# A change to a kernel

A Trainium2 kernel in Tile. Each change is traced through the code before it is run; then its result is given, and at the end why.

## The inputs

From the reference program:

~~~python
D_MODEL = 1024
BATCH = 1
SEQ = 128
DEPTH = 2
DEC_BATCH = 1
DEC_SEQ = 1024
PAST_LEN = 128
GRID_W = 64
EPS = 1e-6
D_CONV = 512
CONV_K = 31
NA_HEADS = 8
HEAD_DIM = 64
D_ATT = NA_HEADS * HEAD_DIM
NA_ROWS = 8
NA_COLS = 16
NA_QCB = 16
NA_KCB = NA_QCB + NA_COLS
ATT_SCALE = HEAD_DIM ** -0.5
Q_BLOCK = 128
D_IN_EVEN = 3 * D_CONV + 4 * D_ATT
SPLITS_EVEN = (D_CONV, 2 * D_CONV, 3 * D_CONV, 3 * D_CONV + D_ATT, 3 * D_CONV + 2 * D_ATT, 3 * D_CONV + 3 * D_ATT)
D_POOL = D_MODEL
POOL_WINDOWS = (2, 4, 8, 16)
POOL_GROUPS = 4
POOL_GD = D_POOL // POOL_GROUPS
kernel_name = 'hybrid_conv_natten_pool_diffusion_step'
_drawn_inputs = setup_inputs
def setup_inputs(seed: int = 0) -> dict:
    key = jax.random.key(seed)
    ks = jax.random.split(key, 32)
    def nrm(k, shape, s):
        return jax.random.normal(k, shape, jnp.float32) * s
    d = D_MODEL
    return {
        'x_prompt': nrm(ks[0], (BATCH, SEQ, d), 1.0),
        'x_sample': nrm(ks[1], (DEC_BATCH, DEC_SEQ, d), 1.0),
        'cache_k_0': nrm(ks[2], (DEC_BATCH, PAST_LEN, NA_HEADS, HEAD_DIM), 1.0),
        'cache_v_0': nrm(ks[3], (DEC_BATCH, PAST_LEN, NA_HEADS, HEAD_DIM), 1.0),
        'c': nrm(ks[4], (DEC_BATCH, d), 1.0),
        'c_ctx': nrm(ks[5], (d,), 1.0),
        'norm_g_0': 1.0 + nrm(ks[6], (d,), 0.02),
        'w_ada_0': nrm(ks[7], (d, 3 * d), 0.5 * d ** -0.5),
        'b_ada_0': nrm(ks[8], (3 * d,), 0.02),
        'w_in_0': nrm(ks[9], (d, D_IN_EVEN), d ** -0.5),
        'conv_w_0': nrm(ks[10], (CONV_K, D_CONV), CONV_K ** -0.5),
        'conv_b_0': nrm(ks[11], (D_CONV,), 0.01),
        'conv_ln_g_0': 1.0 + nrm(ks[12], (D_CONV,), 0.02),
        'conv_ln_b_0': nrm(ks[13], (D_CONV,), 0.01),
        'q_norm_0': 1.0 + nrm(ks[14], (HEAD_DIM,), 0.02),
        'k_norm_0': 1.0 + nrm(ks[15], (HEAD_DIM,), 0.02),
        'rpb_0': nrm(ks[16], (NA_HEADS, 2 * NA_ROWS - 1, 2 * NA_COLS - 1), 0.1),
        'w_out_0': nrm(ks[17], (D_CONV + D_ATT, d), (D_CONV + D_ATT) ** -0.5),
        'norm_g_1': 1.0 + nrm(ks[18], (d,), 0.02),
        'w_ada_1': nrm(ks[19], (d, 3 * d), 0.5 * d ** -0.5),
        'b_ada_1': nrm(ks[20], (3 * d,), 0.02),
        'w_in_1': nrm(ks[21], (d, 2 * D_POOL), d ** -0.5),
        'pool_w_1': nrm(ks[22], (POOL_GROUPS, POOL_GD, POOL_GD), POOL_GD ** -0.5),
        'pool_scale_1': 1.0 + nrm(ks[23], (D_POOL,), 0.02),
        'w_out_1': nrm(ks[24], (D_POOL, d), D_POOL ** -0.5),
    }
def setup_inputs(seed=0):
    import zlib
    import numpy as np
    out = dict(_drawn_inputs(seed))
    spreads = {}
    factors = {'cache_k_0': 7.048,
     'cache_v_0': 5.5,
     'norm_g_0': 2.836,
     'conv_b_0': 8.0,
     'conv_ln_g_0': 8.0,
     'conv_ln_b_0': 38.186,
     'q_norm_0': 8.0,
     'k_norm_0': 3.024,
     'rpb_0': 200.0,
     'norm_g_1': 8.0,
     'b_ada_1': 4.28,
     'pool_scale_1': 68.002}
    for name, (base, spread) in spreads.items():
        noise = np.random.default_rng([zlib.crc32(name.encode()), seed]).standard_normal(out[name].shape)
        drawn = base * np.exp(spread * noise) if base else spread * noise
        out[name] = jnp.asarray(drawn.astype(out[name].dtype))
    for name, factor in factors.items():
        out[name] = (out[name] * factor).astype(out[name].dtype)
    return out
~~~

## The kernel

This version passes the check below. Parts that the changes do not touch are left out, as marked.

~~~python
from collections import deque
from contextlib import ExitStack
import numpy as np
import concourse.bass as bass
import concourse.tile as tile
from concourse import mybir
from concourse.masks import make_identity
F32 = mybir.dt.float32
F32R = mybir.dt.float32r
AF = mybir.ActivationFunctionType
ALU = mybir.AluOpType
AX = mybir.AxisListType
P = 128
EPS = 1e-6
NEG = -1e30
D = 1024
G = 384
SLOT = 1536
WUNIT = 1024
V_C, V_CC, V_NG, V_BA, V_CB, V_LG, V_LB, V_PS, V_QN, V_KN = 0, 8, (16, 48), (24, 56), 80, 84, 88, 92, 100, 101
CB = (0, 8, 24, 32)
JT = (0, 1, 1, 2)
RS = ((0, 0, 0, 0, 0, 1, 2, 3), (4, 5, 6, 7, 8, 8, 8, 8))
DR0 = ((7, 6, 5, 4, 3, 3, 3, 3), (3, 3, 3, 3, 3, 2, 1, 0))
def body(tc, A, O):
    nc = tc.nc
    with ExitStack() as ctx:
        const = ctx.enter_context(tc.tile_pool(name="const", bufs=1))
        wp = ctx.enter_context(tc.tile_pool(name="wp", bufs=2))
        arena = ctx.enter_context(tc.tile_pool(name="arena", bufs=1))
        tmpp = ctx.enter_context(tc.tile_pool(name="tmpp", bufs=5))
        smp = ctx.enter_context(tc.tile_pool(name="smp", bufs=8))
        psp = ctx.enter_context(tc.tile_pool(name="psp", bufs=1, space=bass.MemoryType.PSUM))
        _body(tc, nc, A, O, const, wp, arena, tmpp, smp, psp)
def _body(tc, nc, A, O, const, wp, arena, tmpp, smp, psp):
    ve, se, gp, te, sy = nc.vector, nc.scalar, nc.gpsimd, nc.tensor, nc.sync
    uid = [0]
    def nm(s):
        uid[0] += 1
        return f"{s}_{uid[0]}"
    def slot(i, dtype=F32, name="s"):
        return arena.tile([P, SLOT], dtype, tag=f"S{i}", bufs=1, name=nm(name))
    def bank(tag):
        return psp.tile([P, 512], F32, tag=tag, bufs={"mm": 4, "tp": 2, "cv": 2}[tag], name=nm(tag))
    def tmp(name="t"):
        return tmpp.tile([P, 512], F32, tag="t", name=nm(name))
    def small(n=16, name="sm"):
        t = smp.tile([P, 16], F32, tag="sm", name=nm(name))
        return t[:, :n]
    def gr_tile(dtype=F32):
        return const.tile([P, 2048], dtype, tag="gr", name=nm("gr"))
    gr = gr_tile()
    def gtile(i):
        return gr[:, i * 512 : (i + 1) * 512]
    def f(ap):
        return ap.bitcast(F32)
    ident = const.tile([P, P], F32, name="ident")
    make_identity(nc, ident)
    mhalf = const.tile([P, 16], F32, name="mhalf")
    gp.memset(mhalf, -0.5)
    one = const.tile([P, 1], F32, name="one")
    gp.memset(one, 1.0)
    corr = {}
    for w in (2, 4, 8, 16):
        t = const.tile([P, w], F32, name=f"corr{w}")
# ... lines 66 to 71 left out
    for r0, src, n in (
        (V_C, A["c"][0], 8), (V_CC, A["c_ctx"], 8), (V_NG[0], A["norm_g_0"], 8), (V_BA[0], A["b_ada_0"], 24),
    ):
        (se if r0 == V_CC else sy).dma_start(rows[r0 : r0 + n, :P], src.rearrange("(r p) -> r p", p=P))
    XS = (12, 13, 14, 15, 17, 19, 20, 12, 13)
    def x_src(t):
        return A["x_prompt"][0] if t == 8 else A["x_sample"][0, t * P : (t + 1) * P, :]
    xt = {}
    def load_x(t):
        xt[t] = slot(XS[t], name="x")[:, :D]
        last["x"] = sy.dma_start(xt[t], x_src(t)).ins
    def rstd_of(ss, n, scale, width=1):
        r = small(width, "rstd")
        gp.tensor_scalar(r, ss, scale, EPS, ALU.mult, ALU.add)
        gp.tensor_tensor(r, r, mhalf[:, :width], ALU.pow)
        return r
    normal = set()
    def norm_x(t):
        if t in normal:
            return
        normal.add(t)
        if t not in xt:
            load_x(t)
        ss = small(1, "ss")
        se.activation(slot(18, name="junk")[:, :D], xt[t], AF.Square, accum_out=ss)
        r = rstd_of(ss, D, 1.0 / D)
        ve.tensor_scalar(xt[t], xt[t], r, None, ALU.mult)
    last = {}
# ... lines 100 to 102 left out
    V = const.tile([P, NV], F32, name="V")
    vps = bank("tp")
    te.transpose(out=vps[:, :NV0], in_=rows[:NV0, :P], identity=ident[:NV0, :NV0])
# ... lines 106 to 110 left out
    sc = const.tile([P, 8, 2], F32, name="sc")
    ve.tensor_scalar(sc.rearrange("p k c -> p c k"), cu.rearrange("p (c k) -> p c k", c=2), 0.5, None, ALU.mult)
    vq = const.tile([P, 12], F32, name="vq")
    qn8, lgh, lbh = vq[:, 0:1], vq[:, 1:5], vq[:, 5:9]
    kn = V[:, V_KN : V_KN + 1]
    convw = const.tile([P, 4, 32], F32, name="convw")
    rows2, cwn = tmp("rows2"), tmp("cwn")
    knb = const.tile([P, 64], F32, name="knb")
    late = [
        (rows2[r0 - NV0 : r0 - NV0 + n, :P], src.rearrange("(r p) -> r p", p=P))
        for r0, src, n in (
            (V_CB, A["conv_b_0"], 4), (V_NG[1], A["norm_g_1"], 8), (V_BA[1], A["b_ada_1"], 24),
            (V_LG, A["conv_ln_g_0"], 4), (V_LB, A["conv_ln_b_0"], 4), (V_PS, A["pool_scale_1"], 8),
        )
    ]
    for r0, src in ((V_QN, A["q_norm_0"]), (V_KN, A["k_norm_0"])):
# ... lines 127 to 132 left out
    def late_vectors():
        ps = bank("tp")
        te.transpose(out=ps[:, : NV - NV0], in_=rows2[: NV - NV0, :P], identity=ident[: NV - NV0, : NV - NV0])
        ve.tensor_copy(V[:, NV0:], ps[:, : NV - NV0])
        ve.tensor_scalar(qn8, V[:, V_QN : V_QN + 1], 0.125, None, ALU.mult)
        ve.tensor_scalar(lgh, V[:, V_LG : V_LG + 4], 0.5, None, ALU.mult)
        ve.tensor_scalar(lbh, V[:, V_LB : V_LB + 4], 0.5, None, ALU.mult)
        ps = bank("tp")
        for c in range(4):
            te.transpose(out=ps[:, c * 32 : c * 32 + 31], in_=cwn[:31, c * P : (c + 1) * P], identity=ident[:31, :31])
        ve.tensor_scalar(convw[:, :, :31], ps[:, :P].rearrange("p (c k) -> p c k", c=4)[:, :, :31], 0.5, None, ALU.mult)
    def split(raw, n=WUNIT):
        hi = wp.tile([P, WUNIT], F32R, tag="whi", bufs=4, name=nm("whi"))
        lo = wp.tile([P, WUNIT], F32R, tag="wlo", bufs=4, name=nm("wlo"))
        se.copy(hi[:, :n], raw[:, :n])
        ve.tensor_tensor(lo[:, :n], raw[:, :n], f(hi[:, :n]), ALU.subtract)
        return hi.rearrange("p (k c) -> p k c", c=256), lo.rearrange("p (k c) -> p k c", c=256)
    W0_AT = {1: ((0, 0),), 2: ((0, 1), (1, 0)), 3: ((1, 1),)}
    def load_raw0(c, u):
        wi = A["w_in_0"]
        mem = slot((18, 20)[c], name="raw")[:, :WUNIT] if u else None
        return load_raw([wi[:, c * P : (c + 1) * P], wi[:, 512 + c * P : 512 + (c + 1) * P]], (4 * u,), mem)[0]
    def load_raw(srcs, at=None, mem=None):
        raws = []
        nk = srcs[0].shape[0] // P if srcs else 0
        for k0 in at or range(0, nk, 4):
            n = min(4, nk - k0)
            raw = mem if mem is not None else wp.tile([P, WUNIT], F32, tag="raw", bufs=2, name=nm("raw"))
# ... lines 161 to 170 left out
    def wsl(units, part, k, c0, n):
        return units[k // 4][part][:, k % 4, c0 : c0 + n]
    def hsl(hs, part, k, g, a=0, n=G):
        return hs[g][k // 4][part][:, k % 4, a : a + n]
    def chain_ws(out, units, c0, hs, g, nk=8, ks=None):
        for k in ks or range(nk):
            for i, (a, b) in enumerate(((0, 0), (0, 1), (1, 0))):
                te.matmul(out, wsl(units, a, k, c0, P), hsl(hs, b, k, g), start=(k == 0 and i == 0), stop=(k == nk - 1 and i == 2))
    def chain_tok(out, units, hs, t):
        g, a = t // 3, (t % 3) * P
        for k in range(8):
            for i, (p, q) in enumerate(((0, 0), (0, 1), (1, 0))):
                te.matmul(out, hsl(hs, p, k, g, a, P), wsl(units, q, k, 0, 256), start=(k == 0 and i == 0), stop=(k == 7 and i == 2))
    streams, owed = [], [0.0]
    def bg(ns):
        owed[0] += ns
        i = 0
        while owed[0] > 0 and i < len(streams):
            v = next(streams[i], 0)
            if v == 0:
                del streams[i]
            elif v is None:
                i += 1
            else:
                owed[0] -= v
        owed[0] = min(owed[0], 0.0)
    def bg_until(cond):
        while streams and not cond():
            if next(streams[0], 0) == 0:
                del streams[0]
    paq, pad_ = deque(), [0.0]
    def dma_later(dst, src):
        with tc.issue_after(last["x"]):
            last["d"] = sy.dma_start(dst, src)
    def pa(ns):
        pad_[0] += ns
        while paq and pad_[0] > 0:
            cost, fn = paq.popleft()
            fn()
            pad_[0] -= cost
        if not paq:
            pad_[0] = 0.0
    SH = [const.tile([P, 8, 2], F32, name=f"SH{l}") for l in range(2)]
    SC = [const.tile([P, 8, 2], F32, name=f"SC{l}") for l in range(2)]
    gsc = [tc.dram_tile([2, D], F32, name=f"gsc{l}") for l in range(2)]
    def fin_shift(l, dst, src, k0, n):
        b = V[:, V_BA[l] + k0 : V_BA[l] + k0 + n].unsqueeze(2).broadcast_to([P, n, 2])
        ve.tensor_tensor(dst[:, k0 : k0 + n, :], src, b, ALU.add)
    def fin_scale(l, dst, src, k0, n):
        b = V[:, V_BA[l] + 8 + k0 : V_BA[l] + 8 + k0 + n].unsqueeze(2).broadcast_to([P, n, 2])
        g = V[:, V_NG[l] + k0 : V_NG[l] + k0 + n].unsqueeze(2).broadcast_to([P, n, 2])
        ve.tensor_tensor(dst[:, k0 : k0 + n, :], src, b, ALU.add)
        ve.scalar_tensor_tensor(dst[:, k0 : k0 + n, :], dst[:, k0 : k0 + n, :], 1.0, g, ALU.add, ALU.mult)
    WAS = (0, 1, 2, 3, 4, 5, 6, 7, 8, 9, 10, 11, 16, 21, 22, 23)
    ads = [const.tile([P, P], F32, name=f"ads{i}") for i in range(2)]
# ... lines 226 to 229 left out
    X_AT = {3: (3,)}
# ... lines 231 to 236 left out
        for kh in range(2):
# ... lines 238 to 258 left out
        te.transpose(out=adt[:, :98], in_=t[:98, :], identity=ident[:98, :98])
# ... lines 260 to 265 left out
        def __init__(self, ids):
            self.ids, self.i, self.j = ids, 0, 0
            self.t = None
        def w(self):
            self.i += 1
            return slot(self.ids[self.i % 2], name="wad")[:, :D].rearrange("p (k c) -> p k c", c=256)
        def acc(self):
            if self.t is None:
                self.t = [slot(i, name="ada") for i in self.ids[2:]]
            self.j += 1
            return self.t[0][:, (self.j % 2) * 512 : (self.j % 2 + 1) * 512]
        def prod(self, k):
            return self.t[1][:, (k % 2) * 512 : (k % 2 + 1) * 512]
    class TmpMem(SlotMem):
        nk = 2
        def w(self):
            return tmp("wad").rearrange("p (k c) -> p k c", c=256)
        def acc(self):
            self.j += 1
            return gtile(2 + self.j % 2)
        def prod(self, k):
            return gtile(k % 2)
    def ada_block(l, col, fin, mem):
        src = A[f"w_ada_{l}"]
        st = {}
# ... lines 291 to 303 left out
        def end():
            fin(st["acc"])
# ... lines 306 to 310 left out
    def ada_last():
        paq.append((0.0, ada_end.pop()))
    def pa_drain():
        while paq:
            paq.popleft()[1]()
    def cols_fin(l, fin, dst, k0):
        def fn(acc):
            b = bank("tp")
            t = ads[k0 // 2 % 2]
            rows4 = [(32 * (2 * i + c), acc[:, c * 256 + i * P : c * 256 + (i + 1) * P]) for i in range(2) for c in range(2)]
            for r, a in rows4:
                te.matmul(b[r : r + 1, :P], one, a, start=True, stop=True, tile_position=(0, r))
            for r, _ in rows4:
                ve.tensor_copy(t[r : r + 1, :], b[r : r + 1, :P])
            o = bank("tp")
            te.transpose(out=o[:, :97], in_=t[:97, :], identity=ident[:97, :97])
            fin(l, dst, o[:, :P].rearrange("p (i c r) -> p i c r", i=2, c=2)[:, :, :, 0], k0, 2)
        return fn
    def gate_fin(l, q, n):
        def fn(accs):
            b, r, r2 = bank("tp"), tmp("gr"), tmp("gb")
            sy.dma_start(r2[:33, :n], A[f"b_ada_{l}"][2 * D + q * n : 2 * D + (q + 1) * n].unsqueeze(0).broadcast_to([33, n]))
            ve.tensor_scalar(r2[:33, :n], r2[:33, :n], 0.5, None, ALU.mult)
            for c in range(2):
                te.matmul(b[32 * c : 32 * c + 1, :n], one, accs[c], start=True, stop=True, tile_position=(0, 32 * c))
            for c in range(2):
                p = slice(32 * c, 32 * c + 1)
                ve.scalar_tensor_tensor(r[p, :n], b[p, :n], 0.5, r2[p, :n], ALU.mult, ALU.add)
                sy.dma_start(gsc[l][c : c + 1, q * n : (q + 1) * n], r[p, :n])
        return fn
    def halves_fin(fin):
        return lambda acc: fin([acc[:, c * 256 : (c + 1) * 256] for c in range(2)])
# ... lines 343 to 362 left out
    def load_gates(l):
        gt = {}
        for c in range(2):
            for hf in range(2):
                gt[c, hf] = gtile(2 * c + hf)
                sy.dma_start(gt[c, hf], gsc[l][c : c + 1, hf * 512 : (hf + 1) * 512].broadcast_to([P, 512]))
        return gt
    def make_h(g, src, l, hs, then=None):
        for k in range(8):
            if then and k % 2 == 0:
# ... lines 373 to 385 left out
    def hslots(ids):
        return [
            tuple(slot(i, F32R, "h").rearrange("p (k t) -> p k t", t=G) for i in ids[2 * kh : 2 * kh + 2]) for kh in range(2)
        ]
    h0 = {}
    def make_h0(g, then=None):
        for t in range(3 * g, 3 * g + 3):
            norm_x(t)
        h0[g] = hslots(range(4 * g, 4 * g + 4))
        make_h(g, [xt[t] for t in range(3 * g, 3 * g + 3)], 0, h0, then)
    vs = tc.dram_tile([D, 512], F32, name="vscr")
    y0d = tc.dram_tile([9 * P, D], F32, name="y0scr")
    VP = const.tile([P, 512], F32, name="VP")
    US = (21, 22, 23)
    UW = 1198
    PIECES = {0: ((0, G, 0),), 1: ((G, G, 0),), 2: ((2 * G, 256, 0), (1024 + 15, P, 256))}
    zc, za, qkn = {}, {}, {}
    ut = {}
    def silu2(ps, out, n=G):
        th = tmp("th")
        se.activation(th[:, :n], ps, AF.Tanh, scale=0.5)
        ve.scalar_tensor_tensor(out, th[:, :n], 1.0, ps, ALU.add, ALU.mult)
    NPTS = (4, 10, 13, 14)
# ... lines 409 to 415 left out
        pr = z if k == 0 else gr[:, 1200 + (k % 2) * 400 : 1200 + (k % 2) * 400 + G]
# ... lines 417 to 424 left out
    def tap(c, g, k):
        u = ut[c]
        if k == NPTS[c]:
            accs[c, g] = bank("cv")
        z = zc[g][:, c, :]
        for off, n, o in PIECES[g]:
            src = u[:, off + k : off + k + n]
            acc = accs[c, g][:, o : o + n]
            zp = z[:, o : o + n]
            ve.scalar_tensor_tensor(
                zp if k == 30 else acc, src, convw[:, c, k : k + 1], zp if k == NPTS[c] else acc, ALU.mult, ALU.add
            )
# ... lines 437 to 454 left out
    def ln_stream():
        for g in range(3):
            for v in layer_norm(g):
                yield v
            normed.append(g)
    def layer_norm(g):
        st, bs = {}, []
        def stats_in(i):
            b = bank("tp")
            for c in range(4):
                te.transpose(out=b[:, c * P : (c + 1) * P], in_=zc[g][:, c, i * P : (i + 1) * P], identity=ident)
            bs.append(b)
        def stats(i):
            b = bs.pop(0)
            s6, mv = small(6, "bn"), small(2, "mv")
            ve.bn_stats(s6, b)
            ve.bn_aggr(mv, s6)
            r = rstd_of(mv[:, 1:2], 1, 1.0)
            mr = small(1, "mr")
            ve.tensor_scalar(mr, mv[:, 0:1], r, -1.0, ALU.mult, ALU.mult)
            y = gtile(i)
            se.activation(y, b, AF.Identity, bias=mr, scale=r)
            st[i] = y
        def act_in(c):
            b = bank("tp")
            for i in range(3):
                te.transpose(out=b[:, i * P : (i + 1) * P], in_=st[i][:, c * P : (c + 1) * P], identity=ident)
            bs.append(b)
        def act(c):
            b = bs.pop(0)
            x2 = tmp("x2")
            se.activation(x2[:, :G], b[:, :G], AF.Identity, bias=lbh[:, c : c + 1], scale=lgh[:, c : c + 1])
            th = tmp("th")
            se.activation(th[:, :G], x2[:, :G], AF.Tanh)
            ve.scalar_tensor_tensor(zc[g][:, c, :], th[:, :G], 1.0, x2[:, :G], ALU.add, ALU.mult)
# ... lines 490 to 521 left out
                    def then(k):
                        for w, pa_, pb_ in bs:
                            chain_ws(pa_[:, :G], w, 0, h0, g, ks=(k,))
                            chain_ws(pb_[:, :G], w, P, h0, g, ks=(k,))
# ... lines 526 to 541 left out
    def p_v(vb):
# ... lines 543 to 561 left out
        return fn
    def qk_at(t, pr):
        return qkn[t // 3, pr // 2][:, t % 3, (pr % 2) * 256 : (pr % 2) * 256 + 256]
    def p_qk(pr):
# ... lines 566 to 602 left out
    def p_gb(blk):
        def fn(W):
            if blk == 0:
                bg_until(lambda: len(done) >= 3)
                streams.append(ln_stream())
            for s in range(2):
                for g in range(3):
                    if g not in za:
                        za[g] = slot(21 + g, name="za").rearrange("p (k t) -> p k t", t=G)
                    b = bank("mm")
                    chain_ws(b[:, :G], W, s * P, h0, g)
                    silu2(b[:, :G], za[g][:, 2 * blk + s, :])
# ... lines 615 to 617 left out
    def p_ga(W0, W1):
        for g in range(3):
            for i in range(4):
                b = bank("mm")
                chain_ws(b[:, :G], (W0, W1)[i // 2], (i % 2) * P, h0, g)
                bg(1500)
                bg_until(lambda: len(normed) > g)
                t2 = tmp("t2")
                silu2(b[:, :G], t2[:, :G])
                z = zc[g][:, i, :]
                ve.tensor_tensor(z, z, t2[:, :G], ALU.mult)
            attention_ahead(g)
    TB = tc.dram_tile([16, 3, 8, 15, 32], F32, name="tbias")
    def bias_table():
        t = slot(16, name="neg")
        gp.memset(t[:, :1440], NEG)
        dma_later(TB.rearrange("a b c d e -> (a b) (c d e)"), t[:, :1440])
        rp = A["rpb_0"]
        cs = 3 * 8 * 15 * 32
        def fill(jt, cq, n, w0, dw, i0, di):
            dst = bass.AP(TB.tensor, TB.offset + cq * cs + jt * 3840 + w0, [[32, 120], [cs + dw, n], [1, 16]])
            src = bass.AP(rp.tensor, rp.offset + i0, [[31, 120], [di, n], [1, 16]])
            sy.dma_start(dst, src)
        fill(0, 0, 8, 0, 0, 15, -1)
        fill(0, 8, 8, 0, 1, 7, 0)
# ... lines 643 to 645 left out
    EX = tc.dram_tile([8, 16, 3, 8, 256], F32, name="texp")
    def bias_windows():
        for m in range(8):
            sy.dma_start(
                EX[m].rearrange("q j h k -> (q j h) k"),
                TB[:, :, :, 7 - m : 15 - m, :].rearrange("q j h r w -> (q j h) (r w)"),
            )
    hold = {}
    BS = ((0, 1), (8, 9))
    VS = (6, 7)
    QS = ((2, 3), (10, 11), (2, 3), (10, 11))
    KS = ((4, 5), (12, 14), (4, 5), (12, 14))
    KL = 16
    bias = {}
    def bias_init(hf):
        for e in range(2):
            bias[hf, e] = slot(BS[hf][e], name="bias").rearrange("p (j k) -> p j k", k=512)
            win = bias[hf, e][:, :, 128:512] if hf == 0 else bias[hf, e][:, :, 0:384]
            cx = bias[hf, e][:, :, 0:128] if hf == 0 else bias[hf, e][:, :, 384:512]
            (gp if hf else ve).memset(win, NEG)
            (gp if hf else ve).memset(cx, 0.0)
    def bias_load(pr, hf):
        runs = ((0, 5), (5, 6), (6, 7), (7, 8)) if hf == 0 else ((0, 1), (1, 2), (2, 3), (3, 4), (4, 8))
        for e in range(2):
            h = 2 * pr + e
            for a, b in runs:
                off = 128 + RS[0][a] * 32 if hf == 0 else (RS[1][a] - 4) * 32
                m = 7 - DR0[hf][a]
                sy.dma_start(
                    bias[hf, e][a * 16 : b * 16, :, off : off + 256],
                    EX[m : m + b - a, :, :, h, :].rearrange("m q j k -> (m q) j k"),
                )
    vwd = tc.dram_tile([4, 5, P, 512], F32, name="vwin")
    def ctx_v():
        flat = A["cache_v_0"][0].rearrange("m h d -> m (h d)")
        s = flat.rearrange("(r w) c -> r w c", r=4)
        for j in range(4):
            rot = CB[j] % 32
            if rot == 0:
                dma_later(vwd[j, 4], flat)
            else:
                d = vwd[j, 4].rearrange("(r w) c -> r w c", r=4)
                dma_later(d[:, : 32 - rot, :], s[:, rot:, :])
                dma_later(d[:, 32 - rot :, :], s[:, :rot, :])
    def v_windows():
        for j in range(4):
            sy.dma_start(
                vwd[j, 0:4].rearrange("x (r w) c -> (x r) (w c)", r=4),
                vs.rearrange("(g w) c -> g w c", w=64)[:, CB[j] : CB[j] + 32, :].rearrange("g w c -> g (w c)"),
            )
    def v_load(pr):
        vw = {}
        for jj in range(2):
            t = slot(VS[jj], name="vw")[:, :1280].rearrange("p (x c) -> p x c", c=P)
            sy.dma_start(t, vwd[2 * jj : 2 * jj + 2, :, :, pr * P : (pr + 1) * P].rearrange("j x m c -> m (j x) c"))
            for j in range(2):
                vw[2 * jj + j] = [t[:, 5 * j + x, :] for x in range(5)]
        return vw
    qkT = {}
    H = (slice(0, 64), slice(64, 128))
    def prep(pr):
        qs = [slot(i, F32R, "q")[:, :D] for i in QS[pr]]
        qc = tmp("qc")
        qp, ck = qc[:, 0 : 2 * P], qc[:, 2 * P : 3 * P]
        last["ck"] = sy.dma_start(ck, A["cache_k_0"][0].rearrange("m h d -> m (h d)")[:, pr * P : (pr + 1) * P]).ins
        banks = []
        for t0 in (0, 4, 8):
            b = bank("mm")
            for t in range(t0, min(9, t0 + 4)):
                o = b[:, (t - t0) * P : (t - t0 + 1) * P]
                if t < 8:
                    r = 2 * (t - t0)
                    o = b.rearrange("p (j r c) -> p r j c", j=4, c=16)[:, r : r + 2, :, :]
                te.transpose(out=o, in_=qk_at(t, pr)[:, 0:P], identity=ident)
            if t0 < 8:
                raw = tmp("qr")
                se.activation(raw, b, AF.Copy, scale=qn8)
                for e in range(2):
                    a = qs[e][H[e], t0 * P : t0 * P + 512]
                    gp.tensor_scalar(a, raw[H[e]], 1.0, 0.0, ALU.mult, ALU.add)
                    ve.tensor_tensor(qs[e][H[1 - e], t0 * P : t0 * P + 512], raw[H[e]], f(a), ALU.subtract)
            else:
                se.activation(qp[:, :P], b[:, :P], AF.Copy, scale=qn8)
        for t0 in (0, 4, 8):
            b = bank("mm")
            for t in range(t0, min(9, t0 + 4)):
                te.transpose(out=b[:, (t - t0) * P : (t - t0 + 1) * P], in_=qk_at(t, pr)[:, P : 2 * P], identity=ident)
            if t0 == 8:
                te.transpose(out=b[:, P : 2 * P], in_=ck, identity=ident)
            banks.append(b)
        ks = [slot(i, F32R, "k") for i in KS[pr]]
        kl = slot(KL, F32R, "kl") if pr % 2 else klg[0][:, :SLOT]
        b2 = banks[2]
        for i in range(2):
            raw = tmp("kr")
            se.activation(raw, banks[i], AF.Copy, scale=kn)
            o = slice(256 + i * 512, 768 + i * 512)
            for e in range(2):
                gp.tensor_scalar(ks[e][H[e], o], raw[H[e]], 1.0, 0.0, ALU.mult, ALU.add)
                ve.tensor_tensor(kl[H[e], o], raw[H[e]], f(ks[e][H[e], o]), ALU.subtract)
        raw = tmp("cr")
        se.copy(raw[:, :P], b2[:, P : 2 * P])
        cx = raw[:, :P].rearrange("p (r w) -> p r w", w=32).unsqueeze(2).broadcast_to([P, 4, 2, 32])
        for e in range(2):
            h = H[e]
            for o in (0, 1280):
                hv = ks[e][h, o : o + 256].rearrange("p (r a w) -> p r a w", a=2, w=32)
                lv = kl[h, o : o + 256].rearrange("p (r a w) -> p r a w", a=2, w=32)
                gp.tensor_scalar(hv, cx[h], 1.0, 0.0, ALU.mult, ALU.add)
                ve.tensor_tensor(lv, cx[h], f(hv), ALU.subtract)
            gp.dma_start(ks[e][H[1 - e], :], ks[e][h, :])
        se.activation(qp[:, P : 2 * P], b2[:, :P], AF.Copy, scale=kn)
        qkT[pr] = (qs, ks, kl, qp)
    def softmax_rows(p, ps, bias_ap, n):
        st = small(4, "st")
        if bias_ap is not None:
            ve.tensor_tensor_reduce(out=p, in0=ps, in1=bias_ap, scale=1.0, scalar=-3e38, op0=ALU.add, op1=ALU.max, accum_out=st[:, 0:1])
            src = p
        else:
            ve.tensor_reduce(st[:, 0:1], ps, AX.X, ALU.max)
            src = ps
        ve.tensor_scalar(st[:, 1:2], st[:, 0:1], -1.0, None, ALU.mult)
        se.activation(p, src, AF.Exp, bias=st[:, 1:2], accum_out=st[:, 2:3])
        ve.reciprocal(st[:, 3:4], st[:, 2:3])
        gp.tensor_scalar(p, p, st[:, 3:4], 0.0, ALU.mult, ALU.add)
    def za_tok(c, a, n):
        out = []
        while n > 0:
            g = a // G
            m = min(n, (g + 1) * G - a)
            out.append((za[g][:, c, a - g * G : a - g * G + m], m))
            a, n = a + m, n - m
        return out
    klg = []
    def attn_tile(pr, hf, j, vw):
        qs, ks, kl, qp = qkT[pr]
        pts, bs = [], [bank("mm"), bank("mm")]
        o = 0 if hf == 0 else 512
        qo = slice(hf * 512 + j * P, hf * 512 + (j + 1) * P)
        for i in range(2):
            for e in range(2):
                h = slice(0, P) if i == 0 else H[e]
                kv = (kl if i else ks[e])[h, o : o + 1024].rearrange("p (r c) -> p r c", c=64)[:, :, CB[j] : CB[j] + 32]
                te.matmul(bs[e].rearrange("p (r c) -> p r c", c=32), qs[e][h, qo], kv, start=(i == 0), stop=(i == 1))
        p2 = wp.tile([P, 2, 512], F32, tag="whi", bufs=4, name=nm("p"))
        pt = wp.tile([P, 2, 512], F32, tag="wlo", bufs=4, name=nm("pt"))
        st = small(8, "st")
        for e in range(2):
            ve.tensor_tensor_reduce(
                out=p2[:, e, :], in0=bs[e], in1=bias[hf, e][:, JT[j], :], scale=-1.0, scalar=3e38, op0=ALU.add, op1=ALU.min,
                accum_out=st[:, e : e + 1],
            )
            se.activation(p2[:, e, :], p2[:, e, :], AF.Exp, bias=st[:, e : e + 1], scale=-1.0, accum_out=st[:, 2 + e : 3 + e])
            ve.reciprocal(st[:, 4 + e : 5 + e], st[:, 2 + e : 3 + e])
            gp.tensor_scalar(p2[:, e, :], p2[:, e, :], st[:, 4 + e : 5 + e], 0.0, ALU.mult, ALU.add)
            tb = bank("tp")
            for i in range(4):
                te.transpose(out=tb[:, i * P : (i + 1) * P], in_=p2[:, e, i * P : (i + 1) * P], identity=ident)
            se.copy(pt[:, e, :], tb)
            pts.append(pt[:, e, :])
        ob = bank("cv")
        order = (4, 0, 1, 2) if hf == 0 else (1, 2, 3, 4)
        for i, x in enumerate(order):
            for e in range(2):
                te.matmul(
                    ob[64 * e : 64 * e + 64, :P], vw[j][x][:, 64 * e : 64 * e + 64], pts[e][:, i * P : (i + 1) * P],
                    start=(i == 0), stop=(i == 3),
                )
        r = 0
        for zp, m in za_tok(pr, hf * 512, 512):
            nr = m // 64
            zv = zp.rearrange("p (r c) -> p r c", c=64)[:, :, 16 * j : 16 * j + 16]
            ve.tensor_tensor(zv, ob[:, r * 16 : (r + nr) * 16].rearrange("p (r c) -> p r c", c=16), zv, ALU.mult)
            r += nr
    def attn_prompt(pr):
        qp = qkT[pr][3]
        pts = []
        for e in range(2):
            b = bank("mm")
            te.matmul(b[:, :P], qp[64 * e : 64 * e + 64, :P], qp[64 * e : 64 * e + 64, P : 2 * P], start=True, stop=True)
            p = wp.tile([P, WUNIT], F32, tag="whi", bufs=4, name=nm("p"))
            softmax_rows(p[:, :P], b[:, :P], None, P)
            tb = bank("tp")
            te.transpose(out=tb[:, :P], in_=p[:, :P], identity=ident)
            pt = wp.tile([P, WUNIT], F32, tag="wlo", bufs=4, name=nm("pt"))
            se.copy(pt[:, :P], tb[:, :P])
            pts.append(pt)
        ob = bank("cv")
        for e in range(2):
            te.matmul(ob[64 * e : 64 * e + 64, :P], VP[:, pr * P + 64 * e : pr * P + 64 * e + 64], pts[e][:, :P], start=True, stop=True)
        zv = za[2][:, pr, 256:384]
        ve.tensor_tensor(zv, ob[:, :P], zv, ALU.mult)
    def attention_ahead(g):
        if g == 0:
            pa_drain()
            klg.append(gr_tile(F32R))
            bias_init(0)
            bias_load(0, 0)
        elif g == 1:
            prep(0)
            with tc.issue_after(last["ck"]):
                hold["V"] = v_load(0)
        else:
            bias_init(1)
            bias_load(0, 1)
    def attention():
        nonlocal gr
        vw = hold["V"]
        for pr in range(4):
            attn_prompt(pr)
            for hf in range(2):
                for j in range(4):
                    attn_tile(pr, hf, j, vw)
                    if hf == 0 and j == 3 and pr < 3:
                        bias_load(pr + 1, 0)
                    if hf == 1 and j == 0 and pr < 3:
                        prep(pr + 1)
            if pr == 2:
                hold["R"] = load_right(0, (13, 15, 17, 2, 3, 4))
            if pr < 3:
                bias_load(pr + 1, 1)
                vw = v_load(pr + 1)
        gr = gr_tile()
    def load_right(l, ids):
        hi = [slot(i, F32R, "wrh").rearrange("p (k c) -> p k c", c=512) for i in ids[:3]]
        lo = [slot(i, F32R, "wrl").rearrange("p (k c) -> p k c", c=512) for i in ids[3:]]
        for k0 in range(0, 8, 2):
            raw = wp.tile([P, WUNIT], F32, tag="raw", bufs=2, name=nm("raw"))
            rv = raw.rearrange("p (k c) -> p k c", c=512)
            sy.dma_start(rv, A[f"w_out_{l}"][k0 * P : (k0 + 2) * P, 512:1024].rearrange("(k p) c -> p k c", p=P))
            for k in (k0, k0 + 1):
                if k % 2:
                    se.copy(hi[k // 3][:, k % 3, :], rv[:, k - k0, :])
                else:
                    gp.tensor_scalar(hi[k // 3][:, k % 3, :], rv[:, k - k0, :], 1.0, 0.0, ALU.mult, ALU.add)
                ve.tensor_tensor(lo[k // 3][:, k % 3, :], rv[:, k - k0, :], f(hi[k // 3][:, k % 3, :]), ALU.subtract)
        return hi, lo
    def zsplit(zt, t, ids):
        g, a = t // 3, (t % 3) * P
        hi, lo = (slot(i, F32R, "zs")[:, :D].rearrange("p (k t) -> p k t", t=P) for i in ids)
        for kh in range(2):
            src = zt[g, kh][:, :, a : a + P]
            se.copy(hi[:, 4 * kh : 4 * kh + 4, :], src)
            ve.tensor_tensor(lo[:, 4 * kh : 4 * kh + 4, :], src, f(hi[:, 4 * kh : 4 * kh + 4, :]), ALU.subtract)
        return hi, lo
    def out_left(zs, WL, blks=(0, 1)):
        b = bank("mm")
        for blk in blks:
            for k in range(8):
                for i, (p, q) in enumerate(((0, 0), (0, 1), (1, 0))):
                    te.matmul(
                        b[:, blk * 256 : (blk + 1) * 256], zs[p][:, k, :], wsl(WL[blk], q, k, 0, 256),
                        start=(k == 0 and i == 0), stop=(k == 7 and i == 2),
                    )
        return b
    def out_right(zs, WR):
        b = bank("mm")
        for k in range(8):
            for i, (p, q) in enumerate(((0, 0), (0, 1), (1, 0))):
                te.matmul(b, zs[p][:, k, :], WR[q][k // 3][:, k % 3, :], start=(k == 0 and i == 0), stop=(k == 7 and i == 2))
        return b
    def add_gated(y, b, hf, gate):
        t = tmp("og")
        ve.tensor_tensor(t, b, gate, ALU.mult)
        yv = y[:, hf * 512 : (hf + 1) * 512]
        gp.tensor_tensor(yv, yv, t, ALU.add)
    h1 = {}
    H1S = ((10, 11, 12, 14), (18, 21, 19, 22), (13, 15, 17, 16))
    def out0(WL, WR, gate):
        zt = {(g, kh): (zc, za)[kh][g] for g in range(3) for kh in range(2)}
        xn = []
        for t in range(9):
# ... lines 918 to 958 left out
    UPS = (0, 1)
    DS = ((2, 3), (6, 7))
    z1, dd = {}, {}
    PU0, PU1, PUW = 8, 8 + 1024 + 8, 8 + 1024 + 8 + 128 + 8
    SEG = ((0, PU0, G, 0, 1, 0), (1, PU0 + G, G, 0, 0, 0), (2, PU0 + 2 * G, 256, 0, 0, 1), (2, PU1, P, 256, 1, 1))
    def p_u(gi_):
# ... lines 965 to 989 left out
        return fn
    def pool_stream(u, hi, lo, w):
        for seg in SEG:
            pool_seg(u, seg, hi, lo, w)
            yield 1000.0 + 500 * w.bit_length()
    def pool_seg(u, seg, hi, lo, w):
        g, x0, n, o, first, last = seg
        src, s0 = u, 0
# ... lines 998 to 1021 left out
        def fn(W):
            for s in range(2):
                k = 2 * gi_ + s
                for g in range(3):
                    if (g, k // 4) not in z1:
                        z1[g, k // 4] = slot(Z1S[g][k // 4], name="z1").rearrange("p (k t) -> p k t", t=G)
                    b = bank("mm")
                    chain_ws(b[:, :G], W, s * P, h1, g)
                    silu2(b[:, :G], z1[g, k // 4][:, k % 4, :])
                    bg(3500)
                    pa(3000)
# ... lines 1033 to 1056 left out
    for pr in range(4):
        items.append(([wi0[:, 1536 + pr * P : 1536 + (pr + 1) * P], wi0[:, 2048 + pr * P : 2048 + (pr + 1) * P]], p_qk(pr)))
    for blk in range(2):
        items.append(([wi0[:, 3072 + blk * 256 : 3072 + (blk + 1) * 256]], p_gb(blk)))
    def keep(key, then=None):
        def fn(W):
            hold[key] = W
            if then:
                then()
        return fn
# ... lines 1067 to 1071 left out
    def go_out0():
        gate = load_gates(0)
        out0((hold["L0"], hold["L1"]), hold["R"], gate)
# ... lines 1075 to 1080 left out
    def go_out1():
        pa_drain()
        WR = load_right(1, (10, 11, 12, 14, 18, 21))
        gate = load_gates(1)
        out1((hold["L0"], hold["L1"]), WR, gate, z1)
    items.append(([A["w_out_1"][:, 256:512]], keep("L1", go_out1)))
    mem0 = SlotMem((12, 14, 15, 13))
    def ada_setup():
        for q in range(4):
            ada_block(1, q * 256, cols_fin(1, fin_shift, SH[1], 2 * q), mem0)
        for q in range(4):
            ada_block(1, D + q * 256, cols_fin(1, fin_scale, SC[1], 2 * q), mem0)
        ada_last()
    ada_setup()
    gstream = gate_stream(0)
    def bg_gate():
        for _ in gstream:
            pass
        if gstream in streams:
            streams.remove(gstream)
# ... lines 1101 to 1103 left out
    def ensure(i_split, i_raw):
        for j in range(len(items)):
            if j <= i_raw and j not in raws:
                raws[j] = load_raw(items[j][0])
            if j <= i_split and j not in units:
                units[j] = [split(*r) for r in raws[j]]
# ... lines 1110 to 1121 left out
_INS = ['x_prompt', 'x_sample', 'cache_k_0', 'cache_v_0', 'c', 'c_ctx', 'norm_g_0', 'w_ada_0', 'b_ada_0',
        'w_in_0', 'conv_w_0', 'conv_b_0', 'conv_ln_g_0', 'conv_ln_b_0', 'q_norm_0', 'k_norm_0', 'rpb_0',
        'w_out_0', 'norm_g_1', 'w_ada_1', 'b_ada_1', 'w_in_1', 'pool_w_1', 'pool_scale_1', 'w_out_1']
_OUTS = [(1, 128, 1024), (1, 1024, 1024), (1, 128, 8, 64), (1, 128, 8, 64)]
def kernel(**inputs):
# ... lines 1127 to 1131 left out
    for name in _INS:
        a = _np.ascontiguousarray(inputs[name])
        arrays[f"in_{name}"] = a
        a_in[name] = nc.dram_tensor(f"in_{name}", a.shape, mybir.dt.from_np(a.dtype), kind="ExternalInput").ap()
    for i, shape in enumerate(_OUTS):
        a_out.append(nc.dram_tensor(f"out_{i}", shape, mybir.dt.float32, kind="ExternalOutput").ap())
# ... lines 1138 to 1142 left out
~~~

## The check

Each version is built for the chip and then run in the instruction-level simulator with its race detector on. The run must end, and the outputs must be finite and agree with the reference within bounds. A version can fail by a data race, a semaphore race, a deadlock, NaN or inf, wrong values, a read of memory that it has not written, or a refusal by the build. The simulator fills memory that was never written with NaN and refuses most reads of bytes that still belong to an earlier tile. Tile gives a tile its slot at its first write; tiles of one tag take their slots in the order in which the code first writes them, while other ready work may be reordered; a deadlock over slots is found when the kernel is built.

## Change 1, to the kernel above

~~~diff
--- before.py
+++ after.py
@@ -652,10 +652,9 @@
             )
     hold = {}
     BS = ((0, 1), (8, 9))
-    VS = (6, 7)
-    QS = ((2, 3), (10, 11), (2, 3), (10, 11))
-    KS = ((4, 5), (12, 14), (4, 5), (12, 14))
-    KL = 16
+    QS = ((2, 3), (10, 11))
+    KS = ((4, 5), (None, 12))
+    VS = ((6, 7), (14, 16))
     bias = {}
     def bias_init(hf):
         for e in range(2):
@@ -696,7 +695,7 @@
     def v_load(pr):
         vw = {}
         for jj in range(2):
-            t = slot(VS[jj], name="vw")[:, :1280].rearrange("p (x c) -> p x c", c=P)
+            t = slot(VS[pr % 2][jj], name="vw")[:, :1280].rearrange("p (x c) -> p x c", c=P)
             sy.dma_start(t, vwd[2 * jj : 2 * jj + 2, :, :, pr * P : (pr + 1) * P].rearrange("j x m c -> m (j x) c"))
             for j in range(2):
                 vw[2 * jj + j] = [t[:, 5 * j + x, :] for x in range(5)]
@@ -704,68 +703,51 @@
     qkT = {}
     H = (slice(0, 64), slice(64, 128))
     def prep(pr):
-        qs = [slot(i, F32R, "q")[:, :D] for i in QS[pr]]
-        qc = tmp("qc")
-        qp, ck = qc[:, 0 : 2 * P], qc[:, 2 * P : 3 * P]
-        last["ck"] = sy.dma_start(ck, A["cache_k_0"][0].rearrange("m h d -> m (h d)")[:, pr * P : (pr + 1) * P]).ins
-        banks = []
-        for t0 in (0, 4, 8):
-            b = bank("mm")
-            for t in range(t0, min(9, t0 + 4)):
-                o = b[:, (t - t0) * P : (t - t0 + 1) * P]
-                if t < 8:
-                    r = 2 * (t - t0)
-                    o = b.rearrange("p (j r c) -> p r j c", j=4, c=16)[:, r : r + 2, :, :]
-                te.transpose(out=o, in_=qk_at(t, pr)[:, 0:P], identity=ident)
-            if t0 < 8:
-                raw = tmp("qr")
-                se.activation(raw, b, AF.Copy, scale=qn8)
-                for e in range(2):
-                    a = qs[e][H[e], t0 * P : t0 * P + 512]
-                    gp.tensor_scalar(a, raw[H[e]], 1.0, 0.0, ALU.mult, ALU.add)
-                    ve.tensor_tensor(qs[e][H[1 - e], t0 * P : t0 * P + 512], raw[H[e]], f(a), ALU.subtract)
-            else:
-                se.activation(qp[:, :P], b[:, :P], AF.Copy, scale=qn8)
-        for t0 in (0, 4, 8):
-            b = bank("mm")
-            for t in range(t0, min(9, t0 + 4)):
-                te.transpose(out=b[:, (t - t0) * P : (t - t0 + 1) * P], in_=qk_at(t, pr)[:, P : 2 * P], identity=ident)
-            if t0 == 8:
-                te.transpose(out=b[:, P : 2 * P], in_=ck, identity=ident)
-            banks.append(b)
-        ks = [slot(i, F32R, "k") for i in KS[pr]]
-        kl = slot(KL, F32R, "kl") if pr % 2 else klg[0][:, :SLOT]
-        b2 = banks[2]
-        for i in range(2):
-            raw = tmp("kr")
-            se.activation(raw, banks[i], AF.Copy, scale=kn)
+        st = {}
+        def two_parts(b, hi, lo, sc_):
+            se.activation(hi, b, AF.Copy, scale=sc_)
+            ve.scalar_tensor_tensor(lo, b, sc_, f(hi), ALU.mult, ALU.subtract)
+        def q_half(i):
+            if i == 0:
+                st["q"] = [slot(x, F32R, "q")[:, :D] for x in QS[pr % 2]]
+            b = bank("tp")
+            for t in range(4):
+                o = b.rearrange("p (j r c) -> p r j c", j=4, c=16)[:, 2 * t : 2 * t + 2, :, :]
+                te.transpose(out=o, in_=qk_at(4 * i + t, pr)[:, 0:P], identity=ident)
+            o = slice(i * 512, (i + 1) * 512)
+            two_parts(b, st["q"][0][:, o], st["q"][1][:, o], qn8)
+        def k_half(i):
+            b = bank("tp")
+            for t in range(4):
+                te.transpose(out=b[:, t * P : (t + 1) * P], in_=qk_at(4 * i + t, pr)[:, P : 2 * P], identity=ident)
+            if i == 0:
+                st["k"] = [slot(x, F32R, "k") if x is not None else gr_tile(F32R)[:, :SLOT] for x in KS[pr % 2]]
             o = slice(256 + i * 512, 768 + i * 512)
-            for e in range(2):
-                gp.tensor_scalar(ks[e][H[e], o], raw[H[e]], 1.0, 0.0, ALU.mult, ALU.add)
-                ve.tensor_tensor(kl[H[e], o], raw[H[e]], f(ks[e][H[e], o]), ALU.subtract)
-        raw = tmp("cr")
-        se.copy(raw[:, :P], b2[:, P : 2 * P])
-        cx = raw[:, :P].rearrange("p (r w) -> p r w", w=32).unsqueeze(2).broadcast_to([P, 4, 2, 32])
-        for e in range(2):
-            h = H[e]
-            for o in (0, 1280):
-                hv = ks[e][h, o : o + 256].rearrange("p (r a w) -> p r a w", a=2, w=32)
-                lv = kl[h, o : o + 256].rearrange("p (r a w) -> p r a w", a=2, w=32)
-                gp.tensor_scalar(hv, cx[h], 1.0, 0.0, ALU.mult, ALU.add)
-                ve.tensor_tensor(lv, cx[h], f(hv), ALU.subtract)
-            gp.dma_start(ks[e][H[1 - e], :], ks[e][h, :])
-        se.activation(qp[:, P : 2 * P], b2[:, :P], AF.Copy, scale=kn)
-        qkT[pr] = (qs, ks, kl, qp)
+            two_parts(b, st["k"][0][:, o], st["k"][1][:, o], kn)
+        def rest():
+            qc = tmp("qc")
+            ck = qc[:, 2 * P : 3 * P]
+            last["ck"] = sy.dma_start(ck, A["cache_k_0"][0].rearrange("m h d -> m (h d)")[:, pr * P : (pr + 1) * P]).ins
+            b = bank("tp")
+            te.transpose(out=b[:, 0:P], in_=qk_at(8, pr)[:, 0:P], identity=ident)
+            te.transpose(out=b[:, P : 2 * P], in_=qk_at(8, pr)[:, P : 2 * P], identity=ident)
+            te.transpose(out=b[:, 2 * P : 3 * P], in_=ck, identity=ident)
+            se.activation(qc[:, 0:P], b[:, 0:P], AF.Copy, scale=qn8)
+            se.activation(qc[:, P : 2 * P], b[:, P : 2 * P], AF.Copy, scale=kn)
+            cx = b[:, 2 * P : 3 * P].rearrange("p (r w) -> p r w", w=32).unsqueeze(2).broadcast_to([P, 4, 2, 32])
+            kh, kl = st["k"]
+            hv, lv = (x[:, 0:256].rearrange("p (r a w) -> p r a w", a=2, w=32) for x in (kh, kl))
+            se.copy(hv, cx)
+            ve.tensor_tensor(lv, cx, f(hv), ALU.subtract)
+            for x in (kh, kl):
+                gp.tensor_scalar(x[:, 1280:1536], f(x[:, 0:256]), 1.0, 0.0, ALU.mult, ALU.add)
+            qkT[pr] = (*st["q"], kh, kl, qc[:, : 2 * P])
+        return [lambda: q_half(0), lambda: q_half(1), lambda: k_half(0), lambda: k_half(1), rest]
     def softmax_rows(p, ps, bias_ap, n):
         st = small(4, "st")
-        if bias_ap is not None:
-            ve.tensor_tensor_reduce(out=p, in0=ps, in1=bias_ap, scale=1.0, scalar=-3e38, op0=ALU.add, op1=ALU.max, accum_out=st[:, 0:1])
-            src = p
-        else:
-            ve.tensor_reduce(st[:, 0:1], ps, AX.X, ALU.max)
-            src = ps
+        ve.tensor_reduce(st[:, 0:1], ps, AX.X, ALU.max)
         ve.tensor_scalar(st[:, 1:2], st[:, 0:1], -1.0, None, ALU.mult)
-        se.activation(p, src, AF.Exp, bias=st[:, 1:2], accum_out=st[:, 2:3])
+        se.activation(p, ps, AF.Exp, bias=st[:, 1:2], accum_out=st[:, 2:3])
         ve.reciprocal(st[:, 3:4], st[:, 2:3])
         gp.tensor_scalar(p, p, st[:, 3:4], 0.0, ALU.mult, ALU.add)
     def za_tok(c, a, n):
@@ -776,49 +758,60 @@
             out.append((za[g][:, c, a - g * G : a - g * G + m], m))
             a, n = a + m, n - m
         return out
-    klg = []
-    def attn_tile(pr, hf, j, vw):
-        qs, ks, kl, qp = qkT[pr]
-        pts, bs = [], [bank("mm"), bank("mm")]
+    def scores(pr, hf, j0):
+        qh, ql, kh, kl, _ = qkT[pr]
         o = 0 if hf == 0 else 512
-        qo = slice(hf * 512 + j * P, hf * 512 + (j + 1) * P)
+        ps = []
+        for j in (j0, j0 + 1):
+            bs = [bank("mm"), bank("mm")]
+            qo = slice(hf * 512 + j * P, hf * 512 + (j + 1) * P)
+            for i, (q, k) in enumerate(((qh, kh), (qh, kl), (ql, kh))):
+                for e in range(2):
+                    kv = k[H[e], o : o + 1024].rearrange("p (r c) -> p r c", c=64)[:, :, CB[j] : CB[j] + 32]
+                    te.matmul(bs[e].rearrange("p (r c) -> p r c", c=32), q[H[e], qo], kv, start=(i == 0), stop=(i == 2))
+            p2 = wp.tile([P, 2, 512], F32, tag="whi", bufs=4, name=nm("p"))
+            st = small(8, "st")
+            for e in range(2):
+                ve.tensor_tensor_reduce(
+                    out=p2[:, e, :], in0=bs[e], in1=bias[hf, e][:, JT[j], :], scale=-1.0, scalar=3e38, op0=ALU.add, op1=ALU.min,
+                    accum_out=st[:, e : e + 1],
+                )
+                se.activation(p2[:, e, :], p2[:, e, :], AF.Exp, bias=st[:, e : e + 1], scale=-1.0, accum_out=st[:, 2 + e : 3 + e])
+                ve.reciprocal(st[:, 4 + e : 5 + e], st[:, 2 + e : 3 + e])
+                gp.tensor_scalar(p2[:, e, :], p2[:, e, :], st[:, 4 + e : 5 + e], 0.0, ALU.mult, ALU.add)
+            ps.append(p2)
+        return ps
+    def values(pr, hf, j0, ps, vw):
+        pts = []
         for i in range(2):
+            pt = wp.tile([P, 2, 512], F32, tag="wlo", bufs=4, name=nm("pt"))
             for e in range(2):
-                h = slice(0, P) if i == 0 else H[e]
-                kv = (kl if i else ks[e])[h, o : o + 1024].rearrange("p (r c) -> p r c", c=64)[:, :, CB[j] : CB[j] + 32]
-                te.matmul(bs[e].rearrange("p (r c) -> p r c", c=32), qs[e][h, qo], kv, start=(i == 0), stop=(i == 1))
-        p2 = wp.tile([P, 2, 512], F32, tag="whi", bufs=4, name=nm("p"))
-        pt = wp.tile([P, 2, 512], F32, tag="wlo", bufs=4, name=nm("pt"))
-        st = small(8, "st")
-        for e in range(2):
-            ve.tensor_tensor_reduce(
-                out=p2[:, e, :], in0=bs[e], in1=bias[hf, e][:, JT[j], :], scale=-1.0, scalar=3e38, op0=ALU.add, op1=ALU.min,
-                accum_out=st[:, e : e + 1],
-            )
-            se.activation(p2[:, e, :], p2[:, e, :], AF.Exp, bias=st[:, e : e + 1], scale=-1.0, accum_out=st[:, 2 + e : 3 + e])
-            ve.reciprocal(st[:, 4 + e : 5 + e], st[:, 2 + e : 3 + e])
-            gp.tensor_scalar(p2[:, e, :], p2[:, e, :], st[:, 4 + e : 5 + e], 0.0, ALU.mult, ALU.add)
-            tb = bank("tp")
-            for i in range(4):
-                te.transpose(out=tb[:, i * P : (i + 1) * P], in_=p2[:, e, i * P : (i + 1) * P], identity=ident)
-            se.copy(pt[:, e, :], tb)
-            pts.append(pt[:, e, :])
+                tb = bank("cv" if (i, e) == (1, 0) else "tp")
+                for x in range(4):
+                    te.transpose(out=tb[:, x * P : (x + 1) * P], in_=ps[i][:, e, x * P : (x + 1) * P], identity=ident)
+                if (i, e) == (1, 1):
+                    ve.tensor_copy(pt[:, e, :], tb)
+                else:
+                    se.copy(pt[:, e, :], tb)
+            pts.append(pt)
         ob = bank("cv")
         order = (4, 0, 1, 2) if hf == 0 else (1, 2, 3, 4)
-        for i, x in enumerate(order):
-            for e in range(2):
-                te.matmul(
-                    ob[64 * e : 64 * e + 64, :P], vw[j][x][:, 64 * e : 64 * e + 64], pts[e][:, i * P : (i + 1) * P],
-                    start=(i == 0), stop=(i == 3),
-                )
+        for i in range(2):
+            for n, x in enumerate(order):
+                for e in range(2):
+                    te.matmul(
+                        ob[64 * e : 64 * e + 64, i * P : (i + 1) * P], vw[j0 + i][x][:, 64 * e : 64 * e + 64],
+                        pts[i][:, e, n * P : (n + 1) * P], start=(n == 0), stop=(n == 3),
+                    )
         r = 0
         for zp, m in za_tok(pr, hf * 512, 512):
             nr = m // 64
-            zv = zp.rearrange("p (r c) -> p r c", c=64)[:, :, 16 * j : 16 * j + 16]
-            ve.tensor_tensor(zv, ob[:, r * 16 : (r + nr) * 16].rearrange("p (r c) -> p r c", c=16), zv, ALU.mult)
+            zv = zp.rearrange("p (r c) -> p r c", c=64)[:, :, 16 * j0 : 16 * j0 + 32].rearrange("p r (j c) -> p r j c", j=2)
+            ov = ob[:, : 2 * P].rearrange("p (j r c) -> p r j c", j=2, c=16)[:, r : r + nr, :, :]
+            ve.tensor_tensor(zv, ov, zv, ALU.mult)
             r += nr
     def attn_prompt(pr):
-        qp = qkT[pr][3]
+        qp = qkT[pr][4]
         pts = []
         for e in range(2):
             b = bank("mm")
@@ -838,11 +831,11 @@
     def attention_ahead(g):
         if g == 0:
             pa_drain()
-            klg.append(gr_tile(F32R))
             bias_init(0)
             bias_load(0, 0)
         elif g == 1:
-            prep(0)
+            for piece in prep(0):
+                piece()
             with tc.issue_after(last["ck"]):
                 hold["V"] = v_load(0)
         else:
@@ -850,21 +843,27 @@
             bias_load(0, 1)
     def attention():
         nonlocal gr
-        vw = hold["V"]
-        for pr in range(4):
-            attn_prompt(pr)
-            for hf in range(2):
-                for j in range(4):
-                    attn_tile(pr, hf, j, vw)
-                    if hf == 0 and j == 3 and pr < 3:
-                        bias_load(pr + 1, 0)
-                    if hf == 1 and j == 0 and pr < 3:
-                        prep(pr + 1)
-            if pr == 2:
-                hold["R"] = load_right(0, (13, 15, 17, 2, 3, 4))
-            if pr < 3:
-                bias_load(pr + 1, 1)
-                vw = v_load(pr + 1)
+        steps = [(pr, hf, j0) for pr in range(4) for hf in range(2) for j0 in (0, 2)]
+        vw = {0: hold["V"]}
+        pieces = []
+        sc_ = {0: scores(*steps[0])}
+        for s, (pr, hf, j0) in enumerate(steps):
+            i = s % 4
+            if i == 0 and pr < 3:
+                pieces = prep(pr + 1)
+            if s + 1 < len(steps):
+                sc_[s + 1] = scores(*steps[s + 1])
+                if pr < 3 and i in (0, 2):
+                    bias_load(pr + 1, hf)
+            for piece in pieces[2 * i : 2 * i + 2]:
+                piece()
+            values(pr, hf, j0, sc_.pop(s), vw[pr])
+            if i == 2 and pr < 3:
+                vw[pr + 1] = v_load(pr + 1)
+            if i == 3:
+                attn_prompt(pr)
+                if pr == 2:
+                    hold["R"] = load_right(0, (13, 15, 17, 2, 3, 4))
         gr = gr_tile()
     def load_right(l, ids):
         hi = [slot(i, F32R, "wrh").rearrange("p (k c) -> p k c", c=512) for i in ids[:3]]
~~~

### Trace

1. The diff, in order.
 - Constants: `QS` and `KS` become pairs indexed by `pr % 2`, with `None` meaning the `gr` tag. `VS` becomes (6,7)/(14,16). `KL` is gone.
 - `v_load`: alternates its slots.
 - `prep`: returns five closures, uses bank tag "tp" instead of "mm", keeps hi/lo tiles at 128 partitions, and drops the cross-half Pool DMA.
 - `softmax_rows`: loses an unused branch.
 - `attn_tile`: splits into `scores` (4 "mm" banks, 2 "whi" tiles) and `values` (2 "wlo" tiles, "tp" and "cv" banks).
 - `attn_prompt`: index 4.
 - `attention_ahead`: runs all five pieces.
 - `attention`: a 16-step software pipeline.

2. Shapes in `q_half`. `b.rearrange("p (j r c) -> p r j c", j=4, c=16)[:, 2*t : 2*t+2]` gives 2·4·16 = 128 columns for each t in 0..3, so the bank is filled. `k_half(i)` writes 256+512i to 768+512i, which covers 256..1279. `rest` writes 0..255, then copies them to 1280..1535. All 1536 columns have a writer before `scores` reads `o : o + 1024` with o = 0 or 512. Coverage closes.

3. Operands. `ve.scalar_tensor_tensor(lo, b, sc_, f(hi), ...)` has one PSUM tensor and one SBUF tensor, which meets the Trainium skill's PSUM rule of at most one PSUM tensor input for VectorE. `gp.tensor_scalar(x[:, 1280:1536], f(x[:, 0:256]), ...)` is SBUF only. These are legal.

4. Do two row tiles meet in one bank in `scores`? `q[H[e], qo]` starts at partition 0 or 64, but e selects `bs[e]`, a separate bank. The three products for one e share a row tile. The arithmetic is qh·kh + qh·kl + ql·kh, the same split as before. Closed.

5. Accumulation in `values`. `ob` columns `i * P` are completed for i=0 before i=1 starts. The PSUM page of the Trainium skill says `first_mm` clears bits and not data, so the finished columns survive. The two e groups lie in different quadrants. Closed.

6. Bias reload. At i=0, `scores` of (pr,0,2) is already traced when `bias_load(pr + 1, 0)` overwrites. At i=2, (pr,1,2) is traced before half 1 is reloaded. Closed. V(1) goes to 14 and 16 at s=2, after `rest`. V(2) goes to 6 and 7 at s=6, after `values` for s=3. Their previous holders in `p_qk` are left out, so nothing is claimed about them.

7. First trips. At s=0, `pieces = prep(1)`, and `scores(steps[1])` precedes pieces 0 and 1. At s=1 come `k_half(0)` and `k_half(1)`. At s=2 comes `rest`, which sets `qkT[1]`. At s=3 the slice `[6:8]` is empty and `scores(steps[4])` reads `qkT[1]`, which is present. New q tiles take slots 10 and 11. A middle trip, s=4: `prep(2)` writes slots 2 and 3, whose last reader was `scores(steps[3])` at s=2. It closes.

8. "whi" count: at most 2 tiles for s and 2 for s+1, against `bufs=4`. At i=3 `values(s)` frees two before `attn_prompt` takes two. In order this works, provided `values(s)` can always proceed.

9. The last head pair. What does `pieces` hold at s=12? The line is `if i == 0 and pr < 3: pieces = prep(pr + 1)`. At s=12, pr=3, so the assignment is skipped and `pieces` is still the list returned by `prep(3)` at s=8. The loop `for piece in pieces[2 * i : 2 * i + 2]: piece()` has no `pr` guard and never removes entries. `q_half(0)` and `q_half(1)` of `prep(3)` are therefore traced a second time at s=12, the k halves at s=13, and `rest` at s=14.

10. Is the repeat merely redundant? `q_half(0)` with i == 0 calls `slot(x, F32R, "q")` for `QS[1]` = (10, 11) again. These are new tiles of tags S10 and S11, each with `bufs=1`. The earlier tiles of those tags are in `qkT[3]`, and `scores(steps[14])` at s=13 and `scores(steps[15])` at s=14 still read them. `qkT[3]` is replaced only in `rest`, traced after that `scores` call. So the new tiles' first write, `se.activation(hi, ...)`, must wait for the matmuls of steps[15].

11. What does the repeat hold while waiting? Each half first fills `bank("tp")` by four transposes. That tag has 2 banks. Both fill, and neither is released until `two_parts` has read it. `q_half(0)` waits for slots 10 and 11, and `q_half(1)` writes other columns of the same new tiles, so it waits too. Both "tp" banks stay taken.

12. Who needs "tp" next? `values(3, 0, 0, ...)` at s=12, in `tb = bank("cv" if (i, e) == (1, 0) else "tp")`. Its first tile (0,0) needs "tp" and comes third in tag order, so it cannot be written. The `p2` tiles of steps[12] are thus not fully read, and both stay held.

13. Can steps[15] finish without it? "whi" has 4 slots: 2 for steps[12] and 2 for steps[13], the latter also unread because `values(13)` needs "tp" too. The matmuls of steps[14] may fill the 4 "mm" banks, but their `tensor_tensor_reduce` writes new `p2` tiles, for which no "whi" slot exists. Those "mm" banks stay held, so the matmuls of steps[15] have no bank. Reordering ready work does not help, since each member of the chain is blocked on a slot.

14. The loop closes: `values(12)` → "tp" → repeated `q_half` → S10/S11 → matmuls of steps[15] → "mm" → `p2` of steps[14] → "whi" → `values(12)`. If weights from left-out lines also hold "whi" tiles, there is only less room.

15. Other places. The repeated reads of `qk_at(t, 3)` come after `load_right` at s=11 and postpone the release of those tiles. This adds waits and does not relieve the loop. No value or uninitialised-read fault is met first.

16. Forecast: the data paths and flags hold up, but the stale `pieces` list at pr=3 creates a slot cycle on every schedule, found when the kernel is built. The expected failure is a deadlock.

Verdict before the run: it deadlocks (chance of passing: 4 in 100).

### Result

The version deadlocked.

~~~text
DeadlockException: Deadlock detected!
Tile raw_848_6418 (needed by I-6419, InstDMACopy from kernel.py::874) is waiting for a slot of tag 'raw' of pool 'wp' (bufs=2); all of that tag's slots are held by raw_846_6406, raw_847_6412.
Tile wrh_840_6400 (needed by I-6408, InstTensorScalarPtr from kernel.py::879) is waiting for a slot of tag 'S13' of pool 'arena' (bufs=1); all of that tag's slots are held by qk_359_3503.
Tile wrh_841_6401 (needed by I-6416, InstTensorCopy from kernel.py::877) is waiting for a slot of tag 'S15' of pool 'arena' (bufs=1); all of that tag's slots are held by qk_364_3582.
Tile y_994_7193 (needed by I-7194, InstDMACopy from kernel.py::918) is waiting for a slot of tag 'S9' of pool 'arena' (bufs=1); all of that tag's slots are held by bias_582_5091.
Tile y_962_7025 (needed by I-7026, InstDMACopy from kernel.py::918) is waiting for a slot of tag 'S8' of pool 'arena' (bufs=1); all of that tag's slots are held by bias_581_5088.
Tile zs_963_7027 (needed by I-7029, InstTensorCopy from kernel.py::887) is waiting for a slot of tag 'S5' of pool 'arena' (bufs=1); all of that tag's slots are held by zs_939_6827.
Tile zs_940_6828 (needed by I-6830, InstTensorTensor from kernel.py::888) is waiting for a slot of tag 'S16' of pool 'arena' (bufs=1); all of that tag's slots are held by vw_813_6287.
Tile zs_995_7195 (needed by I-7197, InstTensorCopy from kernel.py::887) is waiting for a slot of tag 'S6' of pool 'arena' (bufs=1); all of that tag's slots are held by zs_951_6927.
Tile tp_863_6483 (needed by I-6484, InstMatmult from kernel.py::791) is waiting for a slot of tag 'tp' of pool 'psp' (bufs=2); all of that tag's slots are held by tp_860_6468, tp_861_6475.
Tile y_1006_7293 (needed by I-7294, InstDMACopy from kernel.py::918) is waiting for a slot of tag 'S0' of pool 'arena' (bufs=1); all of that tag's slots are held by y_938_6825.
[cut]
~~~

## Trying a fix

Steps 9 to 14 found it. `tp_863`, waiting at line 791, is the first transpose bank of `values` at s=12; its holders `tp_860` and `tp_861` are the repeated `q_half` banks. `qk_359` and `qk_364`, blocking S13 and S15, match step 15. The message is cut.

~~~diff
--- before.py
+++ after.py
@@ -850,6 +850,6 @@
         for s, (pr, hf, j0) in enumerate(steps):
             i = s % 4
-            if i == 0 and pr < 3:
-                pieces = prep(pr + 1)
+            if i == 0:
+                pieces = prep(pr + 1) if pr < 3 else []
             if s + 1 < len(steps):
                 sc_[s + 1] = scores(*steps[s + 1])
~~~

With `pieces` empty from s=12, nothing rewrites slots 10 and 11, and the qk tiles end with `rest` at s=10, before `load_right`. In code order "whi" peaks at 4 of 4, "tp" and "cv" stay within their 2, so every slot is freed by earlier code. The remaining risk is left-out weight tiles held through attention, which likely are split only after it, and a numerical or race fault that the deadlock hid. The printed shapes and operands show none. Chance of passing: 88 in 100.

The patched version passed the check.

The pass confirms that emptying the list cures the fault for the check, with the split operands and the pipeline kept; the patched version was not run on a chip. It adds no order and gives up nothing of the change; no other place had to change for the check. "nothing rewrites slots 10 and 11" is too wide: `H1S` and `load_right(1, (10, 11, ...))` reuse them after attention. The remark above on when weights are split is a guess at left-out lines.

## Why change 1 failed

The rule comes from how Tile hands out slots: a new tile's first write waits until every reader of the slot's old tile is done, readers traced later included. Before the change `prep(pr + 1)` ran whole, at its one call under `pr < 3`, so no list could outlive its head pair. The S10, S11, "whi" and "mm" waits are not in the printed message; that part of the loop is recounted from the code.

On a chip. The build stops while the instructions are being ordered, so no program exists and nothing reaches a chip.

The trace in hindsight. The forecast was right. Step 9 decided it by running the guard at s=12, and steps 10 to 14 traced the loop. Step 6 made no claim on the left-out holders in `p_qk`, and step 14's remark on weights in "whi" rests on left-out lines; neither is needed. The pass of the patched version settles the open point on slots 14 and 16 for the simulator.

To carry over. When prefetch work is kept in a list and run in slices inside a software-pipelined loop, run the last outer iteration by hand and check that a skipped reassignment does not leave the old list to run again. If it does, follow the tiles and banks that the repeat takes against the readers still to come.
